# A change to a kernel

A Trainium2 kernel in Tile. Each change is traced through the code before it is run; then its result is given, and at the end why.

## The inputs

From the reference program:

~~~python
D_MODEL = 1024
BATCH = 1
SEQ = 512
DEPTH = 2
HEAD_DIM = 64
N_HEADS_A = D_MODEL // (2 * HEAD_DIM)
N_HEADS_B = D_MODEL // (2 * HEAD_DIM)
N_KV_B = N_HEADS_B // 4
N_HEADS_C = D_MODEL // HEAD_DIM
WINDOW_B = 128
DILATION_PAIRS = ((128, 1), (512, 4), (2048, 16))
BLOCK = 128
D_FF = 4 * D_MODEL
EPS = 1e-6
EVEN_IN_WIDTH = 3 * N_HEADS_A * HEAD_DIM + N_HEADS_B * HEAD_DIM + 2 * N_KV_B * HEAD_DIM
EVEN_MIX_WIDTH = (N_HEADS_A + N_HEADS_B) * HEAD_DIM
ODD_IN_WIDTH = 3 * N_HEADS_C * HEAD_DIM + N_HEADS_C
ODD_MIX_WIDTH = N_HEADS_C * HEAD_DIM
kernel_name = "hybrid_dilated_swa_sink_fox_sqrelu"
_drawn_inputs = setup_inputs
def setup_inputs(seed: int = 0) -> dict:
    key = jax.random.key(seed)
    ks = jax.random.split(key, 18)
    n_even = (DEPTH + 1) // 2
    n_odd = DEPTH // 2
    d = D_MODEL
    def nrm(k, shape, fan_in):
        return jax.random.normal(k, shape, jnp.float32) * fan_in ** -0.5
    def gain(k, shape):
        return 1.0 + 0.02 * jax.random.normal(k, shape, jnp.float32)
    return {
        "x": jax.random.normal(ks[0], (BATCH, SEQ, d), jnp.float32),
        "g_mix": gain(ks[1], (DEPTH, d)),
        "g_mlp": gain(ks[2], (DEPTH, d)),
        "w_in_even": nrm(ks[3], (n_even, d, EVEN_IN_WIDTH), d),
        "a_q_gain": gain(ks[4], (n_even, HEAD_DIM)),
        "a_k_gain": gain(ks[5], (n_even, HEAD_DIM)),
        "b_q_gain": gain(ks[6], (n_even, HEAD_DIM)),
        "b_k_gain": gain(ks[7], (n_even, HEAD_DIM)),
        "b_sinks": 0.5 * jax.random.normal(ks[8], (n_even, N_HEADS_B), jnp.float32),
        "w_out_even": nrm(ks[9], (n_even, EVEN_MIX_WIDTH, d), EVEN_MIX_WIDTH),
        "w_in_odd": nrm(ks[10], (n_odd, d, ODD_IN_WIDTH), d),
        "b_forget": jax.random.uniform(ks[11], (n_odd, N_HEADS_C), jnp.float32, 2.0, 6.0),
        "c_q_gain": gain(ks[12], (n_odd, HEAD_DIM)),
        "c_k_gain": gain(ks[13], (n_odd, HEAD_DIM)),
        "w_out_odd": nrm(ks[14], (n_odd, ODD_MIX_WIDTH, d), ODD_MIX_WIDTH),
        "w_up": nrm(ks[15], (DEPTH, d, D_FF), d),
        "w_down": nrm(ks[16], (DEPTH, D_FF, d), D_FF),
    }
def setup_inputs(seed=0):
    import zlib
    import numpy as np
    out = dict(_drawn_inputs(seed))
    spreads = {}
    factors = {'g_mix': 4.632,
     'a_q_gain': 8.0,
     'a_k_gain': 8.0,
     'b_q_gain': 8.0,
     'b_k_gain': 8.0,
     'c_q_gain': 8.0,
     'c_k_gain': 8.0,
     'b_sinks': 64.0}
    for name, (base, spread) in spreads.items():
        noise = np.random.default_rng([zlib.crc32(name.encode()), seed]).standard_normal(out[name].shape)
        drawn = base * np.exp(spread * noise) if base else spread * noise
        out[name] = __import__('jax').numpy.asarray(drawn.astype(out[name].dtype))
    for name, factor in factors.items():
        out[name] = (out[name] * factor).astype(out[name].dtype)
    return out
~~~

## The kernel

This version passes the check below. Parts that the changes do not touch are left out, as marked.

~~~python
from contextlib import ExitStack
import numpy as np
import concourse.bass as bass
import concourse.tile as tile
from concourse import mybir
from concourse.masks import make_identity
F32 = mybir.dt.float32
F32R = mybir.dt.float32r
BF16 = mybir.dt.bfloat16
I32 = mybir.dt.int32
AF = mybir.ActivationFunctionType
OP = mybir.AluOpType
AX = mybir.AxisListType
PSUM = bass.MemoryType.PSUM
P = 128
S = 512
D = 1024
DC = D // P
NT = S // P
FF = 4096
HD = 64
EPS = 1e-6
BIG = 1e30
HA = 8
HC = 16
RAW = 4
# ... lines 27 to 33 stand in the diff
NORM = 'vgvg'
PSC = 'ggga'
GRAIN = 4
SCENG = ('gg', 'gv', 'vv', 'gv')
STARTPIN = 4
# ... lines 39 to 67 stand in the diff
LAGS = (1, 1, 1)
NB = 86
PAT_MLP = (("act", "dve"),)
PAT_ATT = (('pool', 'dve'), ('pool', 'pool'))
YLO = 'dve'
SSQ = "vector"
def trunk(ctx, tc, x, g_mix, g_mlp, w_in_even, a_q_gain, a_k_gain, b_q_gain, b_k_gain, b_sinks,
          w_out_even, w_in_odd, b_forget, c_q_gain, c_k_gain, w_out_odd, w_up, w_down, out):
    nc = tc.nc
    slopes = (2.0 ** (-8.0 * np.arange(1, 17) / 16)).astype(np.float32)
    consts = ctx.enter_context(tc.tile_pool(name="consts", bufs=1))
    small = ctx.enter_context(tc.tile_pool(name="small", bufs=2))
    act = ctx.enter_context(tc.tile_pool(name="act", bufs=14))
    wp = ctx.enter_context(tc.tile_pool(name="wp", bufs=3))
    ps = ctx.enter_context(tc.tile_pool(name="ps", bufs=1, space=PSUM))
    dram = ctx.enter_context(tc.tile_pool(name="dram", bufs=1, space=bass.MemoryType.DRAM))
    def bank(tag, name):
        return ps.tile([P, 512], F32, tag=tag, bufs=BANKS[tag], name=name)
    def slot(name):
        return act.tile([P, 2, 512], F32R, tag="act", name=name)
    def acc_slot(name):
        return act.tile([P, 2, 512], F32, tag="acc", bufs=4, name=name)
    ident = consts.tile([P, P], F32, name="ident")
    make_identity(nc, ident)
    identb = consts.tile([P, P], BF16, name="identb")
    nc.vector.tensor_copy(identb, ident)
# ... lines 94 to 97 left out
    gcol = consts.tile([P, 40], F32, name="gcol")
# ... lines 99 to 103 left out
    nc.gpsimd.affine_select(out=maskb, in_=maskb, pattern=[[-1, P]], compare_op=OP.is_ge, fill=-BIG,
                            base=0, channel_multiplier=1)
    xsp = dram.tile([DC // 2, P, 2, 512], F32, name="xsp")
# ... lines 107 to 109 left out
    cnt = {"hi": 0, "start": STARTPIN}
    def rsqrt_small(dst, v):
        n = v.shape[2]
        y, t1 = (small.tile([P, NT * 8], F32, tag=f"rsq{i}", name="rsq")[:, :NT * n]
                 .rearrange("p (t h) -> p t h", h=n) for i in range(2))
        b = small.tile([P, NT * 8], I32, tag="rsqb", name="rsqb")[:, :NT * n].rearrange("p (t h) -> p t h", h=n)
        nc.vector.tensor_scalar(b, v.bitcast(I32), 1, None, op0=OP.logical_shift_right)
        nc.vector.tensor_scalar(y.bitcast(I32), b, -1.0, float(0x5f3759df), op0=OP.mult, op1=OP.add)
        for k in range(3):
            nc.vector.scalar_tensor_tensor(t1, v, -0.5, y, op0=OP.mult, op1=OP.mult)
            nc.vector.tensor_mul(t1, t1, y)
            nc.vector.scalar_tensor_tensor(dst if k == 2 else y, t1, 1.5, y, op0=OP.add, op1=OP.mult)
    def col_stats(ms):
        v = small.tile([P, NT], F32, tag="msv", name="msv")
        nc.vector.tensor_scalar(v, ms, 1.0 / D, EPS, op0=OP.mult, op1=OP.add)
# ... lines 125 to 129 left out
    def split(dst_h, dst_l, src, eng, lo="dve"):
        if eng == "act":
            in_order(nc.scalar.copy(dst_h, src))
        elif eng == "pool":
            nc.gpsimd.tensor_scalar(dst_h, src, 1.0, 1.0, op0=OP.mult, op1=OP.mult)
        else:
            nc.vector.tensor_copy(dst_h, src)
        in_order((nc.gpsimd if lo == "pool" else nc.vector).tensor_sub(dst_l, src, dst_h.bitcast(F32)))
    def scale_split(dst_h, dst_l, src, g):
        in_order(nc.scalar.activation(dst_h, src, AF.Copy, scale=g))
        in_order(nc.vector.scalar_tensor_tensor(dst_l, src, g, dst_h.bitcast(F32), op0=OP.mult, op1=OP.subtract))
    def mm3(o, wh, wl, xh, xl, start, stop, pin=False, more=False):
        m = nc.tensor.matmul(o, wh, xh, start=start, stop=False, skip_group_check=more)
        if pin:
            tc.keep_in_program_order(m)
        nc.tensor.matmul(o, wl, xh, start=False, stop=False, skip_group_check=more)
        nc.tensor.matmul(o, wh, xl, start=False, stop=stop, skip_group_check=more)
    def parts(src, eng):
        shape = list(src.shape)
        hi = wp.tile(shape, F32R, tag="whi", bufs=NHI, name="whi")
        lo = wp.tile(shape, F32R, tag="wlo", bufs=NLO, name="wlo")
        split(hi, lo, src, *eng)
        return hi, lo
    def load_w(srcs, w, kw, pat):
        raw = wp.tile([P, kw, w], F32, tag="wraw", bufs=RAW, name="wraw")
        for k, c, src in srcs:
            n, m = src.shape
            nc.sync.dma_start(raw[:, k:k + n // P, c:c + m], src.rearrange("(k p) c -> p k c", p=P))
        m = max(512 // w, 1)
        res = []
        for k in range(0, kw, m):
            cnt["hi"] += 1
            hi, lo = parts(raw[:, k:min(k + m, kw)], pat[cnt["hi"] % len(pat)])
            res += [(hi[:, j], lo[:, j]) for j in range(min(m, kw - k))]
        return res
    def layer_attention(li, hT, w_in, w_out):
        with ExitStack() as c2:
            ap = c2.enter_context(tc.tile_pool(name=f"att{li}", bufs=1, reuse_waits="tile"))
            if li == 0:
# ... lines 169 to 174 left out
            def project(cols, use, ahead=False):
                n = sum(b - a for a, b in cols)
                outs = [bank("pA", f"pj{t}") for t in range(NT)]
# ... lines 178 to 180 left out
                for k0 in range(0, DC, kw):
                    srcs, o = [], 0
                    for a, b in cols:
                        srcs.append((0, o, w_in[k0 * P:(k0 + kw) * P, a:b]))
                        o += b - a
                    ws = load_w(srcs, w, kw, PAT_START if ahead else PAT_ATT)
                    if ahead:
                        yield 0
                    last = k0 + kw == DC
                    for m in range(NT if last else kw):
                        for k, t in ([(k0 + kk, m) for kk in range(kw)] if last else [(k0 + m, t) for t in range(NT)]):
# ... lines 192 to 195 left out
                            hi, lo = ws[kk]
                            nc.tensor.matmul(o, xh, hi[:, :n], start=k == 0, stop=False)
                            nc.tensor.matmul(o, xh, lo[:, :n], start=False, stop=False)
                            nc.tensor.matmul(o, xl, hi[:, :n], start=False, stop=k == DC - 1)
# ... lines 200 to 204 left out
            def norm_heads(outs, nh):
                w = nh * HD
                qk = [ap.tile([P, 2, 512], F32, tag="qk", bufs=4, name="qk") for _ in range(2)]
                ss = small.tile([P, NT, 8], F32, tag="ss", name="ss")
                for t in range(NT):
                    q = qk[t // 2][:, t % 2, :w]
                    nc.scalar.copy(q, outs[t][:, :w])
                    sq = ap.tile([P, 512], F32, tag="sq", bufs=1 + li, name="sq")
                    nc.scalar.activation(sq[:, :w], outs[t][:, :w], AF.Square)
                    nc.vector.reduce_sum(ss[:, t, :nh], sq[:, :w].rearrange("p (h d) -> p h d", d=HD), axis=AX.X)
                v = small.tile([P, NT, 8], F32, tag="ssv", name="ssv")
                for t in range(NT):
                    nc.vector.tensor_scalar(v[:, t, :nh], ss[:, t, :nh], 1.0 / HD, ecol[:, t:t + 1],
                                            op0=OP.mult, op1=OP.add)
# ... lines 219 to 225 left out
            def head_T(qk, off):
                pt = bank("pB", "qkT")
# ... lines 228 to 230 left out
            def prep_q(qk, off):
                pt = head_T(qk, off)
                q = ap.tile([P, 2, 512], F32R, tag="Q", bufs=2, name="Q")
                for h in range(2):
                    r = slice(h * HD, (h + 1) * HD)
                    r2 = slice((1 - h) * HD, (2 - h) * HD)
                    nc.scalar.copy(q[r, h], pt[r])
                    nc.vector.tensor_sub(q[r2, h], pt[r], q[r, h].bitcast(F32))
                return q
            def prep_k(qk, off, g):
                pt = head_T(qk, off)
                ks = []
                for h in range(2):
# ... lines 244 to 246 left out
                    scale_split(k[r, 0], k[r, 1], pt[r], g[r])
                    nc.sync.dma_start(k[r2].bitcast(F32), k[r].bitcast(F32))
                    ks.append(k)
                return ks
            def prep_v(outs, off, nh, i):
                V = vset[i % 2]
                for t in range(NT):
                    src = outs[t][:, off:off + nh * HD].rearrange("p (h d) -> p h d", d=HD)
                    scale_split(V[:, t, :nh, :HD], V[:, t, :nh, HD:], src, rcol[:, t:t + 1])
                return V
            def scores(q, k, j, kind, h, pr):
                bias = ap.tile([P, 512], F32, tag="bias", bufs=2, name="bias")
                if kind == "a":
                    nc.vector.scalar_tensor_tensor(bias, dist, -8.0 * float(slopes[HA + h]), lt, op0=OP.mult, op1=OP.add)
                elif kind == "b":
                    nc.vector.scalar_tensor_tensor(bias[:, :256], dist[:, 256:], -8.0 * float(slopes[h]), lb,
                                                   op0=OP.mult, op1=OP.add)
# ... lines 264 to 268 left out
                for i in range(NT):
                    qs = q[:, j, i * P:(i + 1) * P]
                    s = bank("pB", "S")
# ... lines 272 to 283 left out
                    elif kind == "a":
# ... lines 285 to 287 left out
                    p = ap.tile([P, (i + 1) * P + (4 if i < 2 else 0)], F32, tag=f"P{i}", bufs=2, name="P")
# ... lines 289 to 292 left out
                    nc.vector.tensor_tensor_reduce(
                        out=p[:, :nv], in0=s[:, :nv], in1=b, op0=OP.add, op1=OP.min, scale=-0.125,
                        scalar=nsink[:, h:h + 1] if kind == "b" else 3e38, accum_out=negm[:, i:i + 1])
                    nc.scalar.activation(p[:, :ne], p[:, :ne], AF.Exp, scale=-1.0, bias=negm[:, i:i + 1],
                                         accum_out=den[:, i:i + 1])
                    pr.append(p)
                    nc.vector.reciprocal(rden[:, i:i + 1], den[:, i:i + 1])
                    if PSC[i] == "a":
                        nc.scalar.activation(p[:, :nv], p[:, :nv], AF.Copy, scale=rden[:, i:i + 1])
                    else:
                        eng = nc.gpsimd if PSC[i] == "g" else nc.vector
                        eng.tensor_scalar(p[:, :nv], p[:, :nv], rden[:, i:i + 1], 1.0, op0=OP.mult, op1=OP.mult)
                    yield
            def values(pr, kind, V, vs, yf, j):
                pts = []
                for c in range(NT):
# ... lines 309 to 315 left out
                    if c < 2:
                        d = ap.tile([P, 2, 512 - c * P], F32R, tag=f"PT{c}", bufs=1, name="PT")
                        dst, rhs = d[:, :, :n], d[:, :, :n]
                        cols = slice(c * P, c * P + n)
                    elif c == 2:
                        dst, rhs = p3[:, :, :256], p3[:, :, :256]
                        cols = slice(256, 512)
                    else:
                        dst, rhs = p3[:, :, 384:512], p3[:, :, 256:512]
                        cols = slice(256, 512)
# ... lines 326 to 330 left out
                for n_, c in enumerate((0, 2, 1, 3) if kind == "b" else (0, 1, 2, 3)):
                    rhs, cols = pts[c]
# ... lines 333 to 388 left out
            accs = []
            def out_weights(pairs, c0):
# ... lines 391 to 393 left out
                while k < np_:
# ... lines 395 to 397 left out
                    runs.append((k, 0, w_out[pairs[k] * P:(pairs[m] + 1) * P, c0 * P:c0 * P + w]))
                    k = m + 1
                return load_w(runs, w, np_, PAT_OP)
            def out_part(pairs, first, finish=None, tiles=None):
# ... lines 402 to 404 left out
                for c in range(DC):
# ... lines 406 to 408 left out
                    ws = tiles[c0]
                    cw = slice(e * P, (e + 1) * P)
                    if first and c % 2 == 0:
                        xl = wp.tile([P, 2, 512], F32, tag="wraw", bufs=RAW, name="xl")
                        nc.sync.dma_start(xl, xsp[c // 2])
                        accs.append(acc_slot(f"acc{li}_{c // 2}"))
                    o = bank("pA", "op")
                    for kk, n in enumerate(pairs):
                        mm3(o, ws[kk][0][:, cw], ws[kk][1][:, cw], ys[n][:, 0], ys[n][:, 1], kk == 0, kk == np_ - 1)
                    a = accs[c // 2][:, c % 2]
                    nc.vector.tensor_add(a, o, xl[:, c % 2] if first else a)
                    if finish is not None:
# ... lines 421 to 427 left out
            st = {}
            def v_use(g, i):
                def use(outs):
                    st["v", g] = prep_v(outs, 0, 4, i)
                return use
            def qk_use(key, nh):
                def use(outs):
                    st["qk", key] = norm_heads(outs, nh)
                return use
            def all_of(gen):
                for _ in gen:
                    pass
            if li == 0:
# ... lines 441 to 444 left out
                def att_a(g):
                    def get(p_):
                        qk = st["qk", g]
                        return prep_q(qk, p_ * P), prep_k(qk, 256 + p_ * P, gg[:, 0:1])
                    return attend(get, 256, lambda: st["v", g], lambda j: j, "a", 4 * g, 2, 2 * g)
                def kv_b():
                    def use(outs):
                        st["v", 3] = prep_v(outs, P, 2, 1)
                        st["k", "b"] = norm_heads(outs, 2)
                    return project([(2048, 2304)], use)
                def att_b():
                    def get(p_):
                        if p_ == 0:
                            st["kb"] = prep_k(st["k", "b"], 0, gg[:, 1:2])
                        k = st["kb"][p_ // 2]
                        return prep_q(st["qk", "b"], p_ * P), [k, k]
                    return attend(get, 0, lambda: st["v", 3], lambda j: j // 4, "b", 0, 4, 4)
                first, qk0 = start(ap, hT), qk_a(0)
                for i, n in enumerate((1, 1 + 8 // GRAIN, 1 + 8 // GRAIN, 1 + 8 // GRAIN)):
                    cnt["start"] = i < STARTPIN
                    next(first)
                    for _ in range(n):
                        next(qk0)
                cnt["start"] = False
                for _ in range(8 // GRAIN):
                    next(qk0)
                next(first)
# ... lines 472 to 479 left out
            else:
# ... lines 481 to 489 left out
                def att_c(g):
                    def get(p_):
                        qk = st["qk", g]
                        return prep_q(qk, p_ * P), prep_k(qk, 256 + p_ * P, gg[:, 2:3])
                    return attend(get, 256, lambda: st["v", g], lambda j: j, "c", 4 * g, 2, 2 * g)
# ... lines 495 to 503 left out
            return accs, finish
    def squares(c, a, ssum, pool, on_pool=0):
        if c == 0:
            nc.scalar.activation(ssum, a, AF.Square)
        else:
            sq = pool.tile([P, 512], F32, tag="b", bufs=2, name="sqx")
            nc.scalar.activation(sq, a, AF.Square)
            (nc.gpsimd if c < on_pool else nc.vector).tensor_add(ssum, ssum, sq)
    def token_sums(ssum, pin=False):
        pc = bank("pB", "pc")
        for t in range(NT):
            m = nc.tensor.matmul(pc[:, t:t + 1], ssum[:, t * P:(t + 1) * P], ones[:, :1], start=True, stop=True)
            if pin:
                tc.keep_in_program_order(m)
        return pc[:, :NT]
    def start(ap, hT):
# ... lines 520 to 525 left out
        def gains(rows, n, o):
            pg = bank("pA", "pg")
            nc.tensor.transpose(pg[:, :n], rows[:n, :], ident[:n, :n])
            in_order(nc.vector.tensor_copy(gcol[:, o:o + n], pg[:, :n]))
        def chunk(c):
            pt = bank("pB", "xT")
# ... lines 532 to 536 left out
            h = slot(f"h0_{c}")
            scale_split(h[:, 0], h[:, 1], pt, gcol[:, c:c + 1])
            hT.append(h)
            def spill():
                if c % 2 == 0:
                    xs.append(ap.tile([P, 2, 512], F32, tag="qk", bufs=4, name="xs"))
                nc.scalar.copy(xs[-1][:, c % 2], pt)
                if c % 2:
                    nc.gpsimd.dma_start(xsp[c // 2], xs[-1])
            return spill
        w = bank("pA", "warm")
        for _ in range(WARM):
            nc.tensor.matmul(w[:, :P], identb, identb, start=True, stop=True)
        xs, todo = [], []
# ... lines 551 to 553 left out
        for pair, (half, a, b) in enumerate(XL):
# ... lines 555 to 558 left out
            for c in (2 * pair, 2 * pair + 1):
                todo.append(chunk(c))
# ... lines 561 to 564 left out
            if pair % 2:
                half = pair // 2
                for t in range(NT):
                    junk = ap.tile([P, 512], F32, tag="sq", bufs=1, name="junk")
                    m = nc.scalar.activation(junk, xt[2 * half + t // 2][:, t % 2], AF.Square,
# ... lines 570 to 574 left out
        for i, g in enumerate((a_q_gain, a_k_gain, b_q_gain, b_k_gain, c_q_gain, c_k_gain)):
# ... lines 576 to 584 left out
        nc.vector.tensor_mul(gg, gcol[:, 32:38:2], gcol[:, 33:38:2])
        yield
    def make_tables(ap, dist, lt, lb):
# ... lines 588 to 592 left out
        f = ap.tile([P, 512], F32, tag="sq", bufs=1, name="f")
        nc.vector.tensor_scalar(lt, dist, 128.0, None, op0=OP.is_le)
        for m in (3, 15):
            nc.vector.tensor_scalar(mi, di, m, None, op0=OP.bitwise_and)
            nc.vector.tensor_scalar(f, mi, 0.0, None, op0=OP.is_equal)
            nc.vector.tensor_add(lt, lt, f)
        nc.vector.tensor_scalar(f, dist, 0.0, None, op0=OP.is_ge)
        nc.vector.tensor_mul(lt, lt, f)
        nc.vector.tensor_scalar(f, lt, 0.0, -8.0 * BIG, op0=OP.is_equal, op1=OP.mult)
        for n in (2, 3):
            nc.vector.tensor_scalar(mf, lt, float(n), float(8 * np.log(n)), op0=OP.is_equal, op1=OP.mult)
            nc.vector.tensor_add(f, f, mf)
        nc.vector.tensor_copy(lt, f)
        nc.vector.tensor_scalar(f[:, :256], dist[:, 256:], 0.0, -8.0 * BIG, op0=OP.is_lt, op1=OP.mult)
        nc.vector.tensor_scalar(lb, dist[:, 256:], 128.0, -8.0 * BIG, op0=OP.is_ge, op1=OP.mult)
        nc.vector.tensor_add(lb, lb, f[:, :256])
    def forget(ap, outs):
        z = ap.tile([P, NT, HC], F32, tag="fz", name="fz")
        for t in range(NT):
            nc.vector.scalar_tensor_tensor(z[:, t], outs[t][:, 256:256 + HC], rcol[:, t:t + 1], bfor,
                                           op0=OP.mult, op1=OP.add)
        pz = bank("pB", "pz")
        for t in range(NT):
            nc.tensor.transpose(pz[:HC, t * P:(t + 1) * P], z[:, t], ident)
        e = ap.tile([HC, S], F32, tag="bias", bufs=2, name="fe")
        nc.scalar.activation(e, pz[:HC], AF.Abs)
        nc.scalar.activation(e, e, AF.Exp, scale=-1.0)
        nc.scalar.activation(e, e, AF.Ln, bias=1.0)
        lf = ap.tile([HC, S], F32, tag="bias", bufs=2, name="lf")
        nc.vector.scalar_tensor_tensor(lf, pz[:HC], 0.0, e, op0=OP.min, op1=OP.subtract)
        nc.vector.tensor_scalar_mul(lf, lf, -8.0)
        one = ap.tile([HC, S], F32, tag="sq", bufs=2, name="one")
        nc.vector.memset(one, 1.0)
        cc = ap.tile([HC, S], F32, tag="yf", bufs=1, name="cc")
        nc.vector.tensor_tensor_scan(cc, one, lf, 0.0, op0=OP.mult, op1=OP.add)
        nc.scalar.dma_start(csp, cc)
    def mlp(li, accs, attention_end, last):
# ... lines 630 to 642 stand in the diff
                    tc.keep_in_program_order(m)
            def vec(m):
                pin("v", m)
            def sca(m):
                pin("a", m)
            def pool(m):
                pin("g", m)
# ... lines 650 to 696 stand in the diff
                if last:
                    vec(nc.vector.tensor_scalar(r2col, token_sums(ssum, True), 1.0 / D, EPS, op0=OP.mult, op1=OP.add))
                    vec(nc.vector.reciprocal(r2col, r2col))
                vec(nc.vector.tensor_scalar(ssum, pr, 1.0 / D, EPS, op0=OP.mult, op1=OP.add))
            def scale(a, eng="g"):
                if eng == "v":
                    vec(nc.vector.tensor_mul(a, a, ssum))
                else:
                    pool(nc.gpsimd.tensor_mul(a, a, ssum))
            def scale_residual(dp, eng="gg"):
                for e in range(2):
# ... lines 708 to 714 stand in the diff
                items += [("U", 4 * g + u) for u in range(5, 8)]
            items += [("D", NS, dp) for dp in range(4)]
# ... lines 717 to 723 stand in the diff
            def load(j):
                if j in raws or j >= len(items):
                    return
                it = items[j]
                raws[j] = [wp.tile([P, 4, 256], F32, tag="wraw", bufs=RAW, name="wraw") for _ in range(2)]
                for h in range(2):
                    if it[0] == "D":
                        src = wd[h, :, 4 * it[1]:4 * it[1] + nk(j), it[2] * 256:it[2] * 256 + 256]
                    else:
                        src = w_up[li, h * 512:(h + 1) * 512, it[1] * 256:it[1] * 256 + 256].rearrange(
                            "(k p) c -> p k c", p=P)
                    nc.sync.dma_start(raws[j][h][:, :nk(j)], src)
            def nk(j):
                return 4 - NL if items[j][:2] == ("D", NS) else 4
            def quarter(j, q):
                return raws[j][q % 10 - 1][:, :nk(j), (q // 10 - 1) * P:(q // 10) * P]
            def ws(j, i):
                if (j, i) in sums:
                    return sums[j, i]
# ... lines 743 to 863 stand in the diff
                        halves(s[:, 0], s[:, 1], v[:, e])
                        store[u, e] = s
# ... lines 866 to 872 stand in the diff
                def b_part():
                    s = mp.tile([P, 2, 256], F32R, tag="b11", bufs=5, name="b11")
                    halves(s[:, 0], s[:, 1], v[:, 0, :256])
                    s2 = slot("b2")
                    halves(s2[:, 0], s2[:, 1], v[:, 1])
# ... lines 878 to 888 stand in the diff
            def plan(j):
# ... lines 890 to 928 stand in the diff
            npre = [0]
            for _ in range(PRE0):
                prep(npre[0])
                npre[0] += 1
            catch_up()
            attention_end(finish)
            pinned[0] = True
            for n in range(R + LS):
                early(n)
            for n in range(npre[0], R):
                prep(n)
            catch_up()
# ... lines 941 to 958 stand in the diff
                    f()
                catch_up()
            ss = [store[u, e] for u in range(16 - NL, 16) for e in range(2)]
# ... lines 962 to 968 stand in the diff
                if c % 4 == 0:
                    ws = []
                    for k in range(0, 2 * NL, 2):
                        ws += load_w([(0, 0, w_down[li, (r0 + k) * P:(r0 + k + 2) * P, c * P:(c + 4) * P])], 512, 2, PAT_MLP)
                o = bank("pB", "dn")
                cw = slice(c % 4 * P, c % 4 * P + P)
                for f in range(2 * NL):
                    mm3(o, ws[f][0][:, cw], ws[f][1][:, cw], ss[f][:, 0], ss[f][:, 1], f == 0, f == 2 * NL - 1, f == 0)
                a = accs[c // 2][:, c % 2]
                nc.vector.tensor_add(a, o, a)
                squares(c, a, ssum2, sq_pool, SQP)
                h = slot("hn")
                scale_split(h[:, 0], h[:, 1], a, gcol[:, 8 * (li + 1) + c:8 * (li + 1) + c + 1])
                nh.append(h)
                if c % 2:
                    nc.scalar.dma_start(xsp[c // 2], accs[c // 2])
            col_stats(token_sums(ssum2))
            return nh
    def down_last(li, accs, ss, r2col):
        r0 = FF // P - 2 * NL
        for ch in range(2):
            cs = slice(ch * 512, (ch + 1) * 512)
            ws, rest = [], []
            for k in range(0, 2 * NL, 2):
                ws += load_w([(0, 0, w_down[li, (r0 + k) * P:(r0 + k + 2) * P, cs])], 512, 2, PAT_MLP)
            for m in range(4):
                pt = bank("pB", "fin")
                for c in range(4):
                    nc.tensor.transpose(pt[:, c * P:(c + 1) * P],
                                        accs[2 * ch + c // 2][:, c % 2, m * P:(m + 1) * P], ident)
                if m % 2 == 0:
                    rest.append(act.tile([P, 2, 512], F32, tag="act", name="rest"))
                nc.scalar.activation(rest[m // 2][:, m % 2], pt, AF.Copy, scale=r2col[:, m:m + 1])
            for m in range(4):
                ts = slice(m * P, (m + 1) * P)
                o = bank("pA", "dn")
                for f in range(2 * NL):
                    mm = nc.tensor.matmul(o, ss[f][:, 0, ts], ws[f][0], start=f == 0, stop=False)
                    if f == 0:
                        tc.keep_in_program_order(mm)
                    nc.tensor.matmul(o, ss[f][:, 0, ts], ws[f][1], start=False, stop=False)
                    nc.tensor.matmul(o, ss[f][:, 1, ts], ws[f][0], start=False, stop=f == 2 * NL - 1)
                a = rest[m // 2][:, m % 2]
                nc.vector.scalar_tensor_tensor(a, o, r2col[:, m:m + 1], a, op0=OP.mult, op1=OP.add)
                nc.sync.dma_start(out[0, m * P:(m + 1) * P, cs], a)
    accs, end = layer_attention(0, [], w_in_even[0], w_out_even[0])
    hT = mlp(0, accs, end, False)
    accs, end = layer_attention(1, hT, w_in_odd[0], w_out_odd[0])
    mlp(1, accs, end, True)
_INS = ["x", "g_mix", "g_mlp", "w_in_even", "a_q_gain", "a_k_gain", "b_q_gain", "b_k_gain", "b_sinks",
        "w_out_even", "w_in_odd", "b_forget", "c_q_gain", "c_k_gain", "w_out_odd", "w_up", "w_down"]
def kernel(**inputs):
# ... lines 1021 to 1024 left out
    for name in _INS:
        a = np.ascontiguousarray(inputs[name])
        arrays[f"in_{name}"] = a
        args.append(nc.dram_tensor(f"in_{name}", a.shape, mybir.dt.from_np(a.dtype), kind="ExternalInput").ap())
    o = nc.dram_tensor("out_0", (1, S, D), F32, kind="ExternalOutput").ap()
# ... lines 1030 to 1034 left out
~~~

## The check

Each version is built for the chip and then run in the instruction-level simulator with its race detector on. The run must end, and the outputs must be finite and agree with the reference within bounds. A version can fail by a data race, a semaphore race, a deadlock, NaN or inf, wrong values, a read of memory that it has not written, or a refusal by the build. The simulator fills memory that was never written with NaN and refuses most reads of bytes that still belong to an earlier tile. Tile gives a tile its slot at its first write; tiles of one tag take their slots in the order in which the code first writes them, while other ready work may be reordered; a deadlock over slots is found when the kernel is built.

## Change 1, to the kernel above

~~~diff
--- before.py
+++ after.py
@@ -27,7 +27,7 @@
 NHI = 7
 NLO = 7
 PAT_OP = (('pool', 'pool'), ('pool', 'dve'), ('pool', 'dve'), ('act', 'pool'))
-BTW = ('', '', '12', '0', '', '3q', '', '', '', '', '', '', 's', '', '', '', '', '', '', '')
+SQ = (4, 4, 5, 5, 6, 6, 7, 7, 10)
 R = 6
 PAT_START = (('act', 'dve'), ('act', 'dve'))
 WARM = 24
@@ -39,29 +39,23 @@
 JPIN = 1
 PEPIN = True
 XL = ((0, 0, 256), (0, 256, 512), (1, 0, 512), (1, 0, 0))
-LATES = ()
 RPOS = (-8, 4)
 SQP = 5
 VENG = 'g'
 SC2 = (11, 16, 26, 29)
 SENG = ('vv', 'vv', 'vv', 'gg')
+SENG_W = 'gggg'
 FINL = ((0, 1, 2, 4, 4), (8, 16, 16, 18, 20))
 NL = 1
-CONV = 3
 UNP = True
 AHEAD = ()
 LD1 = 6
 PRE0 = 3
-PRE = (0, 0, 0, 0, 0, 0, 0, 0)
 LS = 2
-FIN = (0, 1, 1, 3, 4)
-FINC = ((0, 1, 1, 1, 1), (1, 2, 2, 3, 3), (0, 1, 2, 4, 5))
-TLATE = 1
-SCALE = (9, 13, 17, 23)
-RELU = 'va'
+FIN = (0, 0, 1, 1, 2)
+FIND = (0, 1, 1, 3, 4)
+SCALE = (13, 16, 20, 24)
 PINS = 'pgva'
-LOD = 1
-COD = 1
 TENG = 'gvgg'
 BANKS = {'pA': 4, 'pB': 4}
 LEADS = (0.0, 0.0, -0.16, 0.33, -0.3, -0.23, -0.09)
@@ -630,13 +624,7 @@
         with ExitStack() as c2:
             mp = c2.enter_context(tc.tile_pool(name=f"mlp{li}", bufs=1, reuse_waits="tile"))
             ssum = consts.tile([P, 512], F32, tag="ssum", name="ssum")
-            x7 = mp.tile([P, 2, 4, 7 * 256], F32R, tag="x7", name="x7")
-            col = {n: i * 256 for i, n in enumerate(("b11", "b21", "b22", "t1", "t3", "t2", "t4"))}
-            x12 = [slot("b12") for _ in range(2)]
-            def xs(name, n=256):
-                return lambda k, part: x7[:, part, k, col[name]:col[name] + n]
-            def b12(k, part):
-                return x12[k // 2][:, part, k % 2 * 256:k % 2 * 256 + 256]
+            xin = mp.tile([P, 2, DC, 512], F32R, tag="xin", name="xin")
             pinned = [False]
             def pin(flag, m):
                 if flag in PINS and (pinned[0] or not UNP):
@@ -650,47 +638,25 @@
             late = []
             def halves(dst_h, dst_l, src):
                 sca(nc.scalar.copy(dst_h, src))
-                lo = lambda: vec(nc.vector.tensor_sub(dst_l, src, dst_h.bitcast(F32)))
-                if LOD:
-                    late.append(lo)
-                else:
-                    lo()
+                late.append(lambda: vec(nc.vector.tensor_sub(dst_l, src, dst_h.bitcast(F32))))
             def catch_up():
                 fs = list(late)
                 late.clear()
                 for f in fs:
                     f()
             def finish(c, a):
-                g = gcol[:, 16 + 8 * li + c:17 + 8 * li + c]
-                k = c % 4
-                if c < 4:
-                    scale_split(xs("b11")(k, 0), xs("b11")(k, 1), a[:, :256], g)
-                    scale_split(b12(k, 0), b12(k, 1), a[:, 256:], g)
-                else:
-                    scale_split(xs("b21", 512)(k, 0), xs("b21", 512)(k, 1), a, g)
+                scale_split(xin[:, 0, c], xin[:, 1, c], a, gcol[:, 16 + 8 * li + c:17 + 8 * li + c])
                 if c == LD1:
                     load(1)
-                for _ in range(PRE[c]):
-                    prep(npre[0])
-                    npre[0] += 1
                 catch_up()
             def t_sums(b, t):
-                b11, b12_, b21, b22 = (b[:, i // 2, i % 2 * 256:i % 2 * 256 + 256] for i in range(4))
+                b11, b12, b21, b22 = (b[:, i // 2, i % 2 * 256:i % 2 * 256 + 256] for i in range(4))
                 t1, t3, t2, t4 = (t[:, i // 2, i % 2 * 256:i % 2 * 256 + 256] for i in range(4))
-                for e, (o, x, y) in zip(TENG, ((t1, b12_, b11), (t3, b22, b12_), (t2, b22, t1), (t4, b21, t2))):
+                for e, (o, x, y) in zip(TENG, ((t1, b12, b11), (t3, b22, b12), (t2, b22, t1), (t4, b21, t2))):
                     if e == "v":
                         vec(nc.vector.tensor_sub(o, x, y))
                     else:
                         pool(nc.gpsimd.tensor_sub(o, x, y))
-            def operands(k):
-                h, t = (act.tile([P, 2, 512], F32, tag="act", name=n) for n in ("h", "t"))
-                for i in range(2):
-                    c = k + 4 * i
-                    sca(nc.scalar.activation(h[:, i], accs[c // 2][:, c % 2], AF.Copy,
-                                             scale=gcol[:, 16 + 8 * li + c:17 + 8 * li + c]))
-                t_sums(h, t)
-                halves(xs("t1", 512)(k, 0), xs("t1", 512)(k, 1), t[:, 0])
-                halves(xs("t2", 512)(k, 0), xs("t2", 512)(k, 1), t[:, 1])
             def mean_squares():
                 pr = bank("pB", "r2")
                 tc.keep_in_program_order(nc.tensor.matmul(pr, ones, ssum, start=True, stop=True))
@@ -708,7 +674,7 @@
                     scale(accs[dp][:, e], eng[e])
             r2col = small.tile([P, NT], F32, tag="r2col", name="r2col")
             NS = 3
-            items = [("C" if u < CONV else "U", u) for u in range(4)]
+            items = [("U", u) for u in range(4)]
             for g in range(NS):
                 items.append(("U", 4 * g + 4))
                 items += [("D", g, dp) for dp in range(4)]
@@ -717,7 +683,7 @@
             pos, first = [], []
             for j, it in enumerate(items):
                 first.append(len(pos))
-                pos += [(j, p) for p in range(4 if it[0] == "C" else 7)]
+                pos += [(j, p) for p in range(4 if it[0] == "U" else 7)]
             NP = len(pos)
             raws, sums, ready, res, store = {}, {}, {}, {}, {}
             wd = w_down[li].rearrange("(u e p) c -> e p u c", e=2, p=P)
@@ -743,121 +709,78 @@
                 if i in (2, 4):
                     ws(j, i // 2 if i == 2 else 2)
                 s = sums[j, i] = mp.tile([P, 4, P], F32, tag=f"s{i}", bufs=1, name="s")[:, :nk(j)]
-                if i == 1:
-                    m = nc.gpsimd.tensor_add(s, quarter(j, 21), quarter(j, 22))
-                elif i == 2:
-                    m = nc.gpsimd.tensor_sub(s, sums[j, 1], quarter(j, 11))
-                elif i == 3:
-                    m = nc.gpsimd.tensor_sub(s, quarter(j, 11), quarter(j, 21))
+                op, x, y = {1: (OP.add, quarter(j, 21), quarter(j, 22)), 2: (OP.subtract, sums.get((j, 1)), quarter(j, 11)),
+                            3: (OP.subtract, quarter(j, 11), quarter(j, 21)),
+                            4: (OP.subtract, quarter(j, 12), sums.get((j, 2)))}[i]
+                if SENG_W[i - 1] == "v":
+                    vec(nc.vector.tensor_tensor(s, x, y, op=op))
                 else:
-                    m = nc.gpsimd.tensor_sub(s, quarter(j, 12), sums[j, 2])
-                pool(m)
+                    pool(nc.gpsimd.tensor_tensor(s, x, y, op=op))
                 return s
-            LATE = ((11, "b11", "X"), (12, "b21", "X"), (4, "b22", "W"), (2, "t2", "Y"), (1, "t1", "Z"), (3, "t3", "Y"),
-                    (22, "t4", "Y"))
             ORDER = ((11, "b11", "X"), (2, "t2", "Y"), (1, "t1", "Z"), (3, "t3", "Y"), (12, "b21", "X"), (22, "t4", "Y"),
                      (4, "b22", "Z"))
-            def step(j, p):
-                return (LATE if items[j] in LATES else ORDER)[p]
             def early(n):
                 if n < NP:
                     j, p = pos[n]
                     load(j)
-                    if items[j][0] != "C" and step(j, p)[0] < 10:
-                        ws(j, step(j, p)[0])
+                    if items[j][0] == "D" and ORDER[p][0] < 10:
+                        ws(j, ORDER[p][0])
             def prep(n):
                 if n >= NP:
                     return
                 j, p = pos[n]
-                if items[j][0] == "C":
+                if items[j][0] == "U":
                     src = quarter(j, (11, 12, 21, 22)[p])
                 else:
-                    i = step(j, p)[0]
+                    i = ORDER[p][0]
                     src = quarter(j, i) if i > 10 else ws(j, i)
                 hi = wp.tile([P, 4, P], F32R, tag="whi", bufs=NHI, name="whi")
                 lo = wp.tile([P, 4, P], F32R, tag="wlo", bufs=NLO, name="wlo")
                 halves(hi[:, :nk(j)], lo[:, :nk(j)], src)
                 ready[n] = hi, lo
-            def direct(j, p, hi, lo):
+            def up(j, p, hi, lo):
                 if p % 2 == 0:
-                    res[j, p] = bank("pA", "up")
+                    res[j, p] = bank(("pA", "pB")[j % 2], "up")
                 o = res[j, p - p % 2]
                 for k in range(4):
-                    st = p % 2 == 0 and k == 0
-                    cols = [(o, xs("b21", 512))] if p % 2 else [(o[:, :256], xs("b11")), (o[:, 256:], b12)]
-                    for w, part, end in ((hi, 0, False), (lo, 0, False), (hi, 1, k == 3 and p % 2)):
-                        for i, (oc, b) in enumerate(cols):
-                            m = nc.tensor.matmul(oc, w[:, k], b(k, part), start=bool(st and i == 0 and w is hi and part == 0),
-                                                 stop=bool(end), skip_group_check=True)
-                            if k == 0 and part == 0 and w is hi:
-                                pin("p", m)
-            def direct_end(j, p):
+                    x = xin[:, :, 4 * (p % 2) + k]
+                    mm3(o, hi[:, k], lo[:, k], x[:, 0], x[:, 1], p % 2 == 0 and k == 0, bool(p % 2 and k == 3),
+                        "p" in PINS and k == 0 and pinned[0])
+            def up_end(j, p):
                 if p == 0:
-                    if items[j][1] < 2:
-                        res[j] = act.tile([P, 2, 512], F32, tag="act", name="u")
-                    else:
-                        res[j] = mp.tile([P, 2, 512], F32, tag="u", bufs=1, name="u")
+                    res[j] = mp.tile([P, 2, 512], F32, tag="u", bufs=2, name="u")
                 if p % 2:
                     sca(nc.scalar.activation(res[j][:, p // 2], res[j, p - 1], AF.Relu))
             def product(j, p, hi, lo):
                 it = items[j]
-                _, name, bk = step(j, p)
+                _, name, bk = ORDER[p]
                 new = (j, bk) not in res
                 if new:
                     res[j, bk] = bank(("pA", "pB")[j % 2], bk)[:, :256]
                 o = res[j, bk]
                 for k in range(nk(j)):
-                    b = (lambda part: xs(name)(k, part)) if it[0] == "U" else store[4 * it[1] + k][name]
+                    b = store[4 * it[1] + k][name]
                     mm3(o, hi[:, k], lo[:, k], b(0), b(1), new and k == 0, k == nk(j) - 1, "p" in PINS and k == 0, not new)
             def combine(j, p):
-                it = items[j]
-                i, _, bk = step(j, p)
+                i, _, bk = ORDER[p]
                 o = res[j, bk]
-                if it[0] == "U":
-                    if i == 11:
-                        u = res[j] = mp.tile([P, 2, 512], F32, tag="u", bufs=1, name="u")
-                        m1, u2, u3 = res[j, "m"] = [mp.tile([P, 256], F32, tag=n, bufs=1, name=n) for n in ("m1", "u2", "u3")]
-                        sca(nc.scalar.copy(m1, o))
-                    u = res[j]
-                    m1, u2, u3 = res[j, "m"]
-                    late_w = res.get((j, "W"))
-                    if i == 2:
-                        vec(nc.vector.tensor_add(u2, o, m1))
-                        if late_w is not None:
-                            vec(nc.vector.tensor_add(u2, late_w, u2))
-                    elif i == 3:
-                        vec(nc.vector.tensor_add(u3, o, m1))
-                        vec(nc.vector.tensor_add(u[:, 1, 256:], res[j, "Z"], u3))
-                    elif i == 12:
-                        sca(nc.scalar.copy(u[:, 0, :256], o))
-                    elif i == 22:
-                        vec(nc.vector.tensor_add(u[:, 1, :256], o, m1))
-                    elif i == (4 if late_w is None else 1):
-                        vec(nc.vector.tensor_add(u[:, 0, 256:], o, u2))
+                a = accs[items[j][2]]
+                if i == 11:
+                    m1 = mp.tile([P, 256], F32, tag="m1", bufs=1, name="m1")
+                    sca(nc.scalar.copy(m1, o))
+                    for e, t in ((0, 1), (1, 1), (1, 0)):
+                        x = a[:, e, t * 256:t * 256 + 256]
+                        pool(nc.gpsimd.tensor_add(x, x, m1))
                 else:
-                    a = accs[it[2]]
-                    if i == 11:
-                        m1 = mp.tile([P, 256], F32, tag="m1", bufs=1, name="m1")
-                        sca(nc.scalar.copy(m1, o))
-                        for e, t in ((0, 1), (1, 1), (1, 0)):
-                            x = a[:, e, t * 256:t * 256 + 256]
-                            pool(nc.gpsimd.tensor_add(x, x, m1))
-                    else:
-                        e, t = {2: (0, 1), 1: (1, 1), 3: (1, 1), 12: (0, 0), 22: (1, 0), 4: (0, 1)}[i]
-                        x = a[:, e, t * 256:t * 256 + 256]
-                        vec(nc.vector.tensor_add(x, o, x))
+                    e, t = {2: (0, 1), 1: (1, 1), 3: (1, 1), 12: (0, 0), 22: (1, 0), 4: (0, 1)}[i]
+                    x = a[:, e, t * 256:t * 256 + 256]
+                    vec(nc.vector.tensor_add(x, o, x))
             def unit_end(j):
                 u = items[j][1]
                 v = res[j]
-                conv = items[j][0] == "C"
-                def relu():
+                def square():
                     for e in range(2):
-                        if conv or RELU[e] == "a":
-                            if not conv:
-                                sca(nc.scalar.activation(v[:, e], v[:, e], AF.Relu))
-                            sca(nc.scalar.activation(v[:, e], v[:, e], AF.Square))
-                        else:
-                            vec(nc.vector.scalar_tensor_tensor(v[:, e], v[:, e], 0.0, v[:, e], op0=OP.max, op1=OP.mult))
+                        sca(nc.scalar.activation(v[:, e], v[:, e], AF.Square))
                 if u >= 16 - NL:
                     def whole(e):
                         s = slot("s")
@@ -866,7 +789,7 @@
                     def scaled(e):
                         if not last:
                             scale(v[:, e], VENG)
-                    return [relu, lambda: scaled(0), lambda: scaled(1), lambda: whole(0), lambda: whole(1)]
+                    return [square, lambda: scaled(0), lambda: scaled(1), lambda: whole(0), lambda: whole(1)]
                 def tsum():
                     t = res[j, "t"] = mp.tile([P, 2, 512], F32, tag="t", bufs=1, name="t")
                     t_sums(v, t)
@@ -878,11 +801,14 @@
                     store[u] = {"b11": lambda part: s[:, part], "b21": lambda part: s2[:, part, :256],
                                 "b22": lambda part: s2[:, part, 256:]}
                 def t_part(i):
-                    s = slot("t13" if i == 0 else "t24")
+                    if i and u % 4 == 0 and u:
+                        s = mp.tile([P, 2, 512], F32R, tag="t24", bufs=2, name="t24")
+                    else:
+                        s = slot("t13" if i == 0 else "t24")
                     halves(s[:, 0], s[:, 1], res[j, "t"][:, i])
                     for n, o in ((("t1", 0), ("t3", 256)), (("t2", 0), ("t4", 256)))[i]:
                         store[u][n] = lambda part, o=o: s[:, part, o:o + 256]
-                return [relu, tsum, b_part, lambda: t_part(0), lambda: t_part(1)]
+                return [square, tsum, b_part, lambda: t_part(0), lambda: t_part(1)]
             todo = {}
             def at(n, f):
                 todo.setdefault(n, []).append(f)
@@ -890,39 +816,28 @@
                 if items[j][0] == "D":
                     return
                 u = items[j][1]
-                ps = unit_end(j)
-                j1 = max(j + 1, min(CONV, 2))
-                n0 = first[j1] if j1 < len(items) else NP
-                offs = FINC[u] if u < len(FINC) else FIN if u < 15 - NL else FINL[u - 15 + NL]
-                for i, f in enumerate(ps):
-                    n = n0 + offs[i]
-                    if u % 4 == 0 and u and i == 4:
-                        n = first[j + 5] + TLATE
-                    at(n, f)
-            for w, n in zip(BTW, range(len(BTW))):
-                for x in w:
-                    if x == "q":
-                        for c in range(DC):
-                            at(n, lambda c=c: squares(c, accs[c // 2][:, c % 2], ssum, sq_pool))
-                    elif x == "s":
-                        at(n, mean_squares)
-                    else:
-                        at(n, lambda k=int(x): operands(k))
+                n0 = first[j + 1]
+                offs = FINL[u - 15 + NL] if u >= 15 - NL else FIND if u % 4 == 0 and u else FIN
+                for i, f in enumerate(unit_end(j)):
+                    at(n0 + offs[i], f)
+            class sq_pool:
+                @staticmethod
+                def tile(shape, dt, tag=None, bufs=None, name=None):
+                    return mp.tile([P, 512], F32, tag="sq", bufs=2, name=name)
+            for c in range(DC):
+                at(SQ[c], lambda c=c: squares(c, accs[c // 2][:, c % 2], ssum, sq_pool))
+            at(SQ[-1], mean_squares)
             for dp in range(4):
-                at(first[2] + SCALE[dp], lambda dp=dp: scale_residual(dp, SCENG[dp]))
+                at(SCALE[dp], lambda dp=dp: scale_residual(dp, SCENG[dp]))
                 if not last:
                     at(first[-4] + SC2[dp], lambda dp=dp: scale_residual(dp, SENG[dp]))
             if not last:
                 at(first[RPOS[0]] + RPOS[1], lambda: vec(nc.vector.reciprocal(ssum, ssum)))
-            class sq_pool:
-                @staticmethod
-                def tile(shape, dt, tag=None, bufs=None, name=None):
-                    return mp.tile([P, 2, 512], F32, tag="t", bufs=1, name=name)[:, 0]
             def end(n):
                 if n < 0:
                     return
                 j, p = pos[n]
-                (direct_end if items[j][0] == "C" else combine)(j, p)
+                (up_end if items[j][0] == "U" else combine)(j, p)
                 if n + 1 == NP or pos[n + 1][0] != j:
                     plan(j)
             early(0)
@@ -941,18 +856,13 @@
             for n, (j, p) in enumerate(pos):
                 early(n + R + LS)
                 hi, lo = ready.pop(n)
-                (direct if items[j][0] == "C" else product)(j, p, hi, lo)
-                if COD:
-                    end(n - 1)
-                    catch_up()
-                else:
-                    catch_up()
-                    end(n)
+                (up if items[j][0] == "U" else product)(j, p, hi, lo)
+                end(n - 1)
+                catch_up()
                 prep(n + R)
                 for f in todo.pop(n, []):
                     f()
-            if COD:
-                end(NP - 1)
+            end(NP - 1)
             catch_up()
             for n in sorted(todo):
                 for f in todo[n]:
@@ -962,7 +872,7 @@
             if last:
                 down_last(li, accs, ss, r2col)
                 return None
-            ssum2 = mp.tile([P, 2, 512], F32, tag="u", bufs=1, name="ssum2")[:, 0]
+            ssum2 = mp.tile([P, 2, 512], F32, tag="u", bufs=2, name="ssum2")[:, 0]
             nh = []
             r0 = FF // P - 2 * NL
             for c in range(DC):
~~~

### Trace

1. Hunks in order.
- Constants: `BTW` becomes `SQ` (nine entries); `SENG_W`, `FIND` added; `FIN`, `SCALE` retimed; Strassen-up switches dropped.
- `x7` and the two `b12` act slots become one tile `xin` [P, 2, 8, 512] F32R in `mp`.
- `halves` always defers the low half; `finish` writes `xin[:, :, c]`; `operands` removed.
- All up items are "U" with 4 positions; "D" items keep 7.
- `ws` builds a dict of operands and calls `tensor_tensor`.
- `up`, `up_end` replace `direct`, `direct_end`; banks alternate `pA`/`pB`; tag `u` has bufs 2.
- `product`, `combine` serve only "D"; `relu` becomes `square`.
- `t_part(1)` of u = 4, 8, 12 uses new tag `t24`, bufs 2.
- `plan`, `squares`, `mean_squares`, `scale_residual` retimed; `sq_pool` gets tag `sq`, bufs 2; `ssum2` stays under tag `u`.

2. Positions. U0..U3 start at 0, 4, 8, 12. U4 16, D0 20 to 47, U5..U7 48, 52, 56; U8 60, D1 64 to 91, U9..U11 92, 96, 100; U12 104, D2 108 to 135, U13..U15 136, 140, 144; D3 148, 155, 162, 169; NP = 176. At step n the order is: matmuls of n, `end(n - 1)`, `catch_up`, `prep(n + R)`, then `todo[n]`. `first[j + 1]` exists for every U item, since D3 follows U15.

3. Arithmetic of `up`. `quarter(j, q)` takes raw half `q % 10 - 1` and column block `q // 10 - 1`. So 11 is rows 0..511, columns 0..127; 12 is rows 512..1023, same columns; 21 and 22 repeat this for columns 128..255. p = 0 pairs with `xin` chunks 0..3, p = 1 with chunks 4..7, matching `4 * (p % 2) + k`. Start is p even, k = 0; stop is p odd, k = 3. The output is one whole bank, 512 fp32, one group of 24 matmuls with no other group in it. `up_end` puts Relu of bank `res[j, 0]` in `[:, 0]` at p = 1 and of `res[j, 2]` in `[:, 1]` at p = 3; `square` then squares both. The result is relu squared with e indexing the 128-feature half, which `wd`'s `(u e p)` expects.

4. Writer of `xin`. `finish(c, a)` writes both parts of chunk c with gain column `16 + 8 * li + c`, inside `attention_end(finish)`, which comes before the position loop. All eight chunks precede the first `up` in program order, provided `finish` runs for every c; that call is left out, and the signature is unchanged.

5. The dict in `ws` is evaluated eagerly. `quarter` only slices; `sums.get` gives None only in entries not chosen. For i = 2 and 4, `ws(j, 1)` or `ws(j, 2)` has run first, so the chosen operand exists. `'gggg'` keeps all four on gpsimd, with SBUF operands only.

6. Order on `ssum`. `squares` c = 0..7 run at 4, 4, 5, 5, 6, 6, 7, 7, `mean_squares` at 10, `scale_residual` at 13, 16, 20, 24. Do the squares see unscaled `accs`? All finish by 7, before 13. Does a D0 `combine` add into an unscaled residual? dp 0 first combines at step 21 against scale at 13; dp 1 at 28 against 16; dp 2 at 35 against 20; dp 3 at 42 against 24. Each scale comes first.
Later: reciprocal at `first[-8] + 4`; items from the end are four D3, U15, U14, U13, then D2 dp 3 at 129, giving 133, after 24. `SC2` gives 159, 164, 174, 177; last combines of D3 are at steps 155, 162, 169 and the final `end(NP - 1)`; 177 runs in the leftover loop after it. `scaled` for U15 runs at 164, after 133.

7. Readiness of `store`. U3 is planned at step 16: square 16, tsum 16, b_part 17, t13 at 17, t24 at 18, lows by `catch_up` of 19; D0 starts at 20. U7: n0 = 60, done by 63, D1 at 64. U11: 104, done by 107, D2 at 108. U14 uses `FINL[0]`: b_part 146, both t parts 148, lows at step 149's `catch_up`. D3 position 148 reads `b11`; 149 reads `t2` of u = 12..14, and its matmuls precede that `catch_up`. Suspicion: is the low half of `t24` for U14 read unwritten?

8. Correction of step 7's base. U14's n0 is `first[j + 1]`, the start of U15, 144: offsets (0, 1, 2, 4, 4) give 144, 145, 146, 148, 148, as computed. At 148 `t_part(0)` and `t_part(1)` each append a low to `late`. Step 149 runs `product` for ORDER[1] = `t2` first, reading `b(1)` of u = 14 in the third matmul of `mm3`, before `catch_up`. This needs a check against the passing code, where U had 7 positions: n0 + 4 was position 4 of U15, three steps before D3. In the new code U15 has only 4 positions, so n0 + 4 is D3's first position. `FINL` was not retimed.

9. Is anything flushing `late` between? After `todo.pop(148)` the loop goes to `early(149 + 8)`, which calls `load` and `ws`; neither calls `catch_up`. Then `product(j, 1)` with `it = ("D", 3, 0)`, `nk = 3`, k = 2 takes `store[14]["t2"]`, set at 148. `mm3` reads `xh = s[:, 0, :256]`, written by `nc.scalar.copy`, and `xl = s[:, 1, :256]`, whose `tensor_sub` is still in `late`. In program order the read precedes the write, so the dependency formed is write after read. u = 14 is not a multiple of 4, so `s` is `slot("t24")`, an act slot of a 14-slot tag used many times before; its part 1 bytes belong to an earlier tile. The simulator refuses such a read. This holds on every schedule, in the layer-0 mlp already.

10. Slots of tag `act`, 14. Each u takes b2, t13, t24. Before D0: 12 for U0..U3, U4 adds b2 and t13 at 21 and 23, making 14; its t24 goes to `mp`. Same at U8, U12. At D3: U12 two, U13 three, U14 three, U15 two at 166 and 168; ten. No cycle appears. `b11` with 5 slots holds U0..U4; U5's comes at 53, after D0. `t24` with 2 slots: U12's follows U4's release after D1.

11. Tags `u`, `t`. Tile `u` of U2 is first written at step 10; U0's last read is b_part's low at step 6. Tag `t`: tsum of U1 at 8, U0's last read at 7. PSUM: two banks per U item, three per D item, alternating tags of four. All releases precede their reuse.

12. Space in `mp` per partition: `xin` 32 KiB against `x7` 56 KiB; additions are `u` +4, `t24` +8, `sq` +4; `u2`, `u3` go. Net lower.

13. Weighing. No build fault was found in slots, space or operands. The one certain fault is at position 149: the `t2` product reads the low half of U14's `t24` slot before the deferred `tensor_sub` writes it. The forecast is a refused read of bytes still held by an earlier tile, ahead of any wrong value.

Verdict before the run: it reads memory that it has not written, or goes out of bounds (chance of passing: 4 in 100).

### Result

The version read memory that it had not written, or went out of bounds.

~~~text
RuntimeError: Attempt to read data for sbuf tensor t24_6176 (id: 973) accessed memory that's potentially conflicting with
  - t24_5121 (line 81, 
~~~

## Trying a fix

Steps 8 and 9 found it. `t24_6176` is the refused read, likely U14's slot at position 149. `t24_5121` is the earlier tile on those bytes; `line 81` belongs to its entry, which is then cut. Both `t_part` offsets in `FINL[0]` must fall inside U15's four positions.

~~~diff
--- before.py
+++ after.py
@@ -46,5 +46,5 @@
 SENG = ('vv', 'vv', 'vv', 'gg')
 SENG_W = 'gggg'
-FINL = ((0, 1, 2, 4, 4), (8, 16, 16, 18, 20))
+FINL = ((0, 1, 2, 3, 3), (8, 16, 16, 18, 20))
 NL = 1
 UNP = True
~~~

Both `t_part` calls of U14 now run at 147, and the `catch_up` of step 148 writes their low halves before position 149 multiplies `t2`. `b11` is already complete for 148. U3, U7 and U11 finish before their D items. The order of the `act` tiles and their count stay the same, and no space is added, so a new slot cycle is unlikely. What remains is a race or wrong values that the refused read hid. Chance of passing: 86 in 100.

The patched version passed the check.

The pass confirms that flushing U14's `t24` low half before position 149 removes the refused read. It cures the fault; no chip run was made. "Both `t_part` offsets in `FINL[0]` must fall" inside U15's positions is false: `t_part(0)` at 148 would have its low half flushed at 149, before `t1` is read at 150. Moving it gives up one position of delay; `FIN` and `FIND` need no mending.

## Why change 1 failed

The rule comes from the code: `halves` writes the high half at once and queues the low half's `tensor_sub` in `late`, which `catch_up()` flushes only after the next position's matmuls. A part therefore has to run at least two positions before its first reader.

The same `FINL` stood in the passing kernel, where U15's 7 positions put `t_part(1)` at n0 + 4 and the `t2` read at n0 + 8.

A chip would be harmed too: the read precedes the write in program order, so the matmul takes an earlier tile's bytes as its low term. The size of that error is not run.

The trace in hindsight. Steps 8 and 9 decided it by the real cause: the offsets and the read ahead of `catch_up` recount correctly. Step 10 is false in "Same at U8, U12": there the live `act` slots are 2 + 9 + 2 = 13, not 14. Step 4 rested on the left-out call of `finish`; the patched version's simulator pass settles that doubt, and the slot and space checks, for the check. Step 9's "in the layer-0 mlp already" follows from the code; the message names no layer. The trace named no second fault.

To carry over. When a change shortens the number of positions per item in a hand-scheduled loop, recompute every offset table it leaves untouched, add the one-step delay of any deferred write, and compare the result with the first reader's position.
